# A change to a kernel

A Trainium2 kernel in raw Bass. Each change is traced through the code before it is run; then its result is given, and at the end why.

## The inputs

From the reference program:

~~~python
D_MODEL = 1024
BATCH = 1
SEQ = 256
DEPTH = 1
DEC_BATCH = 1
DEC_SEQ = 1024
PAST_LEN = 256
GRID_W = 64
N_DIR = 2
HG_WIDTH = 512
HG_HEADS = 4
HG_DK = 128
HG_DV = HG_WIDTH // HG_HEADS
HG_CHUNK = 16
LRU_WIDTH = 512
LRU_BLOCKS = 8
LRU_BLOCK = LRU_WIDTH // LRU_BLOCKS
LRU_C = 8.0
CONV_W = 4
CONV_LEFT = 2
D_FF = 4 * D_MODEL
EPS = 1e-6
POS_BASE = 10000.0
HG_QF = N_DIR * HG_HEADS * HG_DK
SPLITS = (HG_QF, 2 * HG_QF, 2 * HG_QF + HG_WIDTH, 2 * HG_QF + 2 * HG_WIDTH,
          2 * HG_QF + 2 * HG_WIDTH + LRU_WIDTH)
IN_COLS = 2 * HG_QF + 2 * HG_WIDTH + 2 * LRU_WIDTH
MIX_WIDTH = HG_WIDTH + LRU_WIDTH
kernel_name = "hybrid_hgrn2_rglru_diffusion_step"
_drawn_inputs = setup_inputs
def setup_inputs(seed: int = 0) -> dict:
    key = jax.random.key(seed)
    ks = jax.random.split(key, 26)
    def nrm(k, shape, s):
        return jax.random.normal(k, shape, jnp.float32) * s
    a8 = jax.random.uniform(ks[20], (DEPTH, N_DIR, LRU_WIDTH), jnp.float32, minval=0.9, maxval=0.999)
    a = a8 ** (1.0 / LRU_C)
    lam = jnp.log(a) - jnp.log1p(-a)
    return {
        'x_prompt': nrm(ks[0], (BATCH, SEQ, D_MODEL), 1.0),
        'x_sample': nrm(ks[1], (DEC_BATCH, DEC_SEQ, D_MODEL), 1.0),
        'c': nrm(ks[2], (DEC_BATCH, D_MODEL), 1.0),
        'state_hgrn': nrm(ks[3], (DEC_BATCH, DEPTH, N_DIR, HG_HEADS, HG_DK, HG_DV), 0.3),
        'state_rglru': nrm(ks[4], (DEC_BATCH, DEPTH, N_DIR, LRU_WIDTH), 0.5),
        'c_ctx': nrm(ks[5], (D_MODEL,), 1.0),
        'w_ada': nrm(ks[6], (DEPTH, D_MODEL, 6 * D_MODEL), 0.5 * D_MODEL ** -0.5),
        'b_ada': nrm(ks[7], (DEPTH, 6 * D_MODEL), 0.02),
        'norm1_gain': 1.0 + nrm(ks[8], (DEPTH, D_MODEL), 0.02),
        'norm2_gain': 1.0 + nrm(ks[9], (DEPTH, D_MODEL), 0.02),
        'w_in': nrm(ks[10], (DEPTH, D_MODEL, IN_COLS), D_MODEL ** -0.5),
        'hg_lb_logits': nrm(ks[11], (DEPTH + 1, N_DIR, HG_HEADS, HG_DK), 0.5),
        'hg_norm_gain': 1.0 + nrm(ks[12], (DEPTH, HG_HEADS, HG_DV), 0.02),
        'conv_w': nrm(ks[13], (DEPTH, CONV_W, LRU_WIDTH), CONV_W ** -0.5),
        'conv_b': nrm(ks[14], (DEPTH, LRU_WIDTH), 0.02),
        'lru_wa': nrm(ks[15], (DEPTH, N_DIR, LRU_BLOCKS, LRU_BLOCK, LRU_BLOCK), LRU_BLOCK ** -0.5),
        'lru_ba': nrm(ks[16], (DEPTH, N_DIR, LRU_WIDTH), 0.02),
        'lru_wx': nrm(ks[17], (DEPTH, N_DIR, LRU_BLOCKS, LRU_BLOCK, LRU_BLOCK), LRU_BLOCK ** -0.5),
        'lru_bx': nrm(ks[18], (DEPTH, N_DIR, LRU_WIDTH), 0.02),
        'lru_lambda': lam,
        'w_out': nrm(ks[21], (DEPTH, MIX_WIDTH, D_MODEL), MIX_WIDTH ** -0.5),
        'w_ff1': nrm(ks[22], (DEPTH, D_MODEL, D_FF), D_MODEL ** -0.5),
        'w_ff2': nrm(ks[23], (DEPTH, D_FF, D_MODEL), D_FF ** -0.5),
        'final_gain': 1.0 + nrm(ks[24], (D_MODEL,), 0.02),
    }
def setup_inputs(seed=0):
    import zlib
    import numpy as np
    out = dict(_drawn_inputs(seed))
    spreads = {}
    factors = {'state_hgrn': 64.0,
     'state_rglru': 3.594,
     'norm1_gain': 3.32,
     'norm2_gain': 18.345,
     'hg_norm_gain': 23.437,
     'lru_ba': 21.96,
     'lru_bx': 8.0,
     'final_gain': 24.529}
    for name, (base, spread) in spreads.items():
        noise = np.random.default_rng([zlib.crc32(name.encode()), seed]).standard_normal(out[name].shape)
        drawn = base * np.exp(spread * noise) if base else spread * noise
        out[name] = __import__('jax').numpy.asarray(drawn.astype(out[name].dtype))
    for name, factor in factors.items():
        out[name] = (out[name] * factor).astype(out[name].dtype)
    return out
~~~

## The kernel

This version passes the check below. Parts that the changes do not touch are left out, as marked.

~~~python
import concourse.bass as bass
from concourse import mybir
from contextlib import ExitStack
F32 = mybir.dt.float32
F32R = mybir.dt.float32r
I32 = mybir.dt.int32
ALU = mybir.AluOpType
ACT = mybir.ActivationFunctionType
P = 128
D_MODEL = 1024
CTX, LAT = 256, 1024
TOKENS = CTX + LAT
GRID_W = 64
KT = D_MODEL // P
IN_BLOCKS, FF_BLOCKS, ADA_BLOCKS = 32, 32, 48
# ... lines 16 to 25 left out
PER_HEAD = 8
# ... lines 27 to 42 left out
def ds(at, n=1):
    return bass.ds(at, n)
def peeled(eng, n, body):
    body(0)
    with eng.Fori(1, n) as i:
        body(i)
def first(i):
    return isinstance(i, int) and i == 0
# ... lines 51 to 53 left out
    eng.wait_ge(sem, value)
    eng.wait_ge(g.constants_ready, 1)
def exact_product(nc, out, w_hi, w_lo, x_hi, x_lo, start, stop):
# ... lines 57 to 62 stand in the diff
    ctx = ExitStack()
    with ctx:
        sem = lambda n: ctx.enter_context(nc.semaphore(n))
        cond = at(nc, "cond", [P, KT, 2], F32, 190)
        cond_s = g.cond_s
        ada_raw = at(nc, "ada_raw", [P, 4, D_MODEL], F32, 104)
        x_tok = at(nc, "x_tok", [P, 2, D_MODEL], F32, 164)
# ... lines 70 to 78 stand in the diff
        squared = [sem(f"squared{s}") for s in range(2)]
        added_up = [sem(f"added_up{s}") for s in range(2)]
        summed = [sem(f"summed{s}") for s in range(2)]
        mod_ready, setup = sem("mod_ready"), sem("setup")
        n_lat = LAT // (2 * P)
# ... lines 84 to 86 left out
        block = ctx.enter_context(nc.Block())
        @block.sync
        def _(sp):
            def load_x(i):
                for s in range(2):
                    sp.wait_ge(x_used[s], i + 1)
                    sp.dma_start(x_tok[:, s, :], a["x_sample"][ds((i * 2 + s) * P, P), :]).then_inc(x_in[s], 16)
            def load_ada(i):
                for j in range(4):
                    if not first(i):
                        sp.wait_ge(ada_used[j], i)
                    sp.dma_start(ada_raw[:, j, :], a["w_ada"][ds(i * 4 + j), :, :].rearrange("a p n -> p (a n)")
                                 ).then_inc(ada_in[j], 16)
            sp.dma_start(g.ident[:, :], a["ident"]).then_inc(consts_in, 16)
            sp.dma_start(x_tok[:, 0, :], a["x_prompt"][0:P, :]).then_inc(x_in[0], 16)
            sp.dma_start(x_tok[:, 1, :], a["x_prompt"][P:2 * P, :]).then_inc(x_in[1], 16)
            load_ada(0)
            load_x(0)
# ... lines 105 to 110 stand in the diff
            act.dma_start(pos[:, :], a["pos"]).then_inc(pos_in, 16)
            act.dma_start(g.vecs[:, :], a["vecs"]).then_inc(pos_in, 16)
            act.wait_ge(cond_in, 16)
            nc.scalar.activation(cond_s[:, :, :], cond[:, :, :], ACT.Silu).then_inc(cond_ready, 1)
            for s in range(2):
                act.wait_ge(x_moved[s], 2)
                nc.scalar.activation(sq[:, s, :, :], x[:, :, s * P:(s + 1) * P], ACT.Square).then_inc(squared[s], 1)
            with act.Fori(0, n_lat) as i:
                for s in range(2):
                    act.wait_ge(added_up[s], i + 1)
                    wait_apart(g, act, x_moved[s], i * 2 + 4)
                    nc.scalar.activation(sq[:, s, :, :], x[:, :, ds(CTX + (i * 2 + s) * P, P)], ACT.Square
                                         ).then_inc(squared[s], 1)
        @block.tensor
        def _(pe):
            pe.wait_ge(consts_in, 16)
            def turn(i):
                for s in range(2):
                    pe.wait_ge(x_in[s], i * 16 + 16)
                    if not first(i):
                        pe.wait_ge(x_moved[s], i * 2)
                    for f in range(KT):
                        last = nc.tensor.transpose(g.bank[2 * s + f // 4][:, (f % 4) * P:(f % 4 + 1) * P],
                                                   x_tok[:, s, f * P:(f + 1) * P], g.ident[:, :])
                    last.then_inc(x_used[s], 1)
            def sums(i):
                pe.wait_ge(g.constants_ready, 1)
                for s in range(2):
                    pe.wait_ge(added_up[s], i + 1)
# ... lines 140 to 158 stand in the diff
            nc.vector.memset(g.eps[:, :], EPS).then_inc(setup, 1)
            for s in range(CTX // P):
                dve.wait_ge(x_used[s], 1)
                for half in range(2):
                    nc.vector.tensor_copy(x[:, 4 * half:4 * half + 4, s * P:(s + 1) * P],
                                          g.bank[2 * s + half][:, :].rearrange("p (f t) -> p f t", f=4)
                                          ).then_inc(x_moved[s], 1)
            def add_up(i):
                for s in range(2):
# ... lines 168 to 170 left out
                    nc.vector.tensor_reduce(sq_sum[:, s, :], sq[:, s, :, :].rearrange("p k t -> p t k"),
                                            axis=mybir.AxisListType.X, op=ALU.add).then_inc(added_up[s], 1)
            add_up(0)
            dve.wait_ge(pos_in, 32)
            with dve.Fori(0, n_lat) as i:
                for s in range(2):
                    dve.wait_ge(x_used[s], i + 2)
                    for r in range(2):
                        nc.vector.tensor_tensor(
                            x[:, 0:4, ds(CTX + (i * 2 + s) * P + r * GRID_W, GRID_W)],
                            g.bank[2 * s][:, :].rearrange("p (f t) -> p f t", f=4)[:, :, r * GRID_W:(r + 1) * GRID_W],
                            pos_r[:, :, ds(i * 4 + s * 2 + r)].broadcast_to([P, 4, GRID_W]), ALU.add
                        ).then_inc(x_moved[s] if r else setup, 1)
                    nc.vector.tensor_tensor(
                        x[:, 4:8, ds(CTX + (i * 2 + s) * P, P)].rearrange("p f (r c) -> p f r c", r=2),
                        g.bank[2 * s + 1][:, :].rearrange("p (f r c) -> p f r c", f=4, r=2),
# ... lines 187 to 194 stand in the diff
            dve.wait_ge(mod_ready, 1)
            nc.vector.scalar_tensor_tensor(g.amp1[:, :, :], g.mod[:, 8:16, :], 1.0,
                                           g.v("norm1", 0, 8).unsqueeze(2).broadcast_to([P, 8, 2]), ALU.add, ALU.mult
                                           ).then_inc(mod_ready, 1)
            dve.wait_ge(mod_ready, 2)
class Norm:
    PAIRS = KT // 2
# ... lines 202 to 218 left out
    def sync(self, sp):
        for s in range(2):
            sp.dma_start(self.weights.raw[:, s, :], self.source[s, :, :]).then_inc(self.weights.raw_in[s], 16)
    def scalar(self, act):
        nc, g = self.nc, self.g
        nc.scalar.activation(self.root[:, :], g.bank[5][:, 0:CHUNKS], ACT.Sqrt, bias=g.eps[:, 0:1],
                             scale=1.0 / D_MODEL).then_inc(self.rooted, 1)
# ... lines 226 to 237 left out
    def tensor(self, pe):
        nc, g = self.nc, self.g
        pe.wait_ge(self.rstd_ready, 1)
        for b, (c0, kc) in enumerate(GROUPS):
            for c in range(kc):
                last = nc.tensor.matmul(g.bank[b][:, c * P:(c + 1) * P],
                                        self.rstd[:, c0 + c:c0 + c + 1].broadcast_to([P, P]), g.ident[:, :],
                                        start=True, stop=True)
            last.then_inc(self.spread, 1)
    def vector(self, dve):
# ... lines 248 to 251 left out
        def scale(i):
            for s in range(2):
                if not first(i):
                    dve.wait_ge(self.lo_done[s], i * len(SEGS))
                for t0, n, c in SEGS:
                    nc.vector.scalar_tensor_tensor(self.tmp[:, s, t0:t0 + n], self.part(self.x, i * 2 + s, t0, n),
                                                   self.gain_amp(i * 2 + s, c), self.rstd_all[:, t0:t0 + n],
                                                   ALU.mult, ALU.mult).then_inc(self.scaled[s], 1)
# ... lines 260 to 274 left out
    def first_products(self, pe, banks, signal):
# ... lines 276 to 278 left out
        for k in range(KT):
            self.wait_tile(pe, k)
            for s in range(2):
                for b, (t0, n) in enumerate(TOK_BLOCKS):
                    last = exact_product(nc, g.bank[banks[3 * s + b]][:, 0:n], w.hi[:, s, k * P:(k + 1) * P],
                                         w.lo[:, s, k * P:(k + 1) * P], g.h_hi[:, k, t0:t0 + n],
                                         g.h_lo[:, k, t0:t0 + n], k == 0, k == KT - 1)
                    if k == KT - 1:
                        last.then_inc(signal(s, b), 1)
def split_weights(nc, act, dve, i, s, ring):
    if act is not None:
# ... lines 290 to 292 left out
        nc.scalar.activation(ring.hi[:, s, :], ring.raw[:, s, :], ACT.Copy).then_inc(ring.hi_ready[s], 1)
# ... lines 294 to 297 left out
class Ring:
    def __init__(self, nc, name, kb, sem=None, raw_slots=2):
        if sem is not None:
            two = lambda n: [sem(f"{name}{n}{s}") for s in range(2)]
            self.raw_in, self.hi_ready, self.lo_ready, self.used = two("raw_in"), two("hi_ready"), two("lo_ready"), two("used")
        self.raw = at(nc, name + "raw", [P, raw_slots, D_MODEL], F32, kb)
# ... lines 304 to 320 left out
class Banks:
# ... lines 322 to 328 left out
        self.where, self.count = {}, dict.fromkeys(MIX_BANKS, 0)
# ... lines 330 to 337 left out
    def wait_free(self, eng, h, name):
        b, n = self.where[name]
        eng.wait_ge(self.free[b], h * self.count[b] + n + 1)
    def wait_full(self, eng, h, name):
        b, n = self.where[name]
        eng.wait_ge(self.full[b], h * self.count[b] + n + 1)
    def wait_read(self, eng, h, name):
        b, n = self.where[name]
        eng.wait_ge(self.free[b], h * self.count[b] + n + 2)
# ... lines 347 to 368 left out
def small_constants(nc, dve, g, small, done, from_act):
    count = [0]
    def link(ins):
        count[0] += 1
        ins.then_inc(done, 1)
        dve.wait_ge(done, count[0])
# ... lines 375 to 398 left out
def projections_and_mixers(nc, g, a):
    ctx = ExitStack()
    with ctx:
        ctx.enter_context(nc.cleanup_on_exit())
        sem = lambda n: nc.alloc_semaphore("mx_" + n)
        two = lambda n: [sem(f"{n}{s}") for s in range(2)]
        buf = lambda n, shape, kb, dt=F32: at(nc, "mx_" + n, shape, dt, kb)
        row = [P, TOKENS]
        norm = Norm(nc, g, sem, "norm1_", g.x_first, lambda k, c: g.amp1[:, ds(k), c], lambda k, c: g.m(k, c),
                    g.in_ring, a["w_in"])
# ... lines 409 to 415 stand in the diff
        k = [buf("k0", row, at_row(4)), buf("k1", row, at_row(5))]
        v = buf("v", row, at_row(6))
        scores = buf("scores", [P, CHUNKS, P], at_row(6))
        gate = buf("gate", row, at_row(7))
        v_tok = buf("v_tok", [P, CHUNKS, P], at_row(8))
        k_tok = [buf("k_tok0", [P, CHUNKS, P], at_row(9)), buf("k_tok1", [P, CHUNKS, P], at_row(10))]
        state = [buf("state0", [P, CHUNKS, P], at_row(11)), buf("state1", [P, CHUNKS, P], at_row(12))]
        lx, lg = buf("lx", row, at_row(13)), buf("lg", row, at_row(14))
# ... lines 424 to 436 left out
        small = buf("small", [P, 16, 8], 203)
        early_hi, early_lo = buf("early_hi", [P, 6, TOKENS], 0, F32R), buf("early_lo", [P, 6, TOKENS], 30, F32R)
        early_raw = buf("early_raw", [P, 6, TOKENS], 30)
        out_raw = buf("out_raw", [P, D_MODEL], 60)
        out_hi, out_lo = buf("out_hi", [P, 2, D_MODEL], 64, F32R), buf("out_lo", [P, 2, D_MODEL], 72, F32R)
        late_raw, late_w_lo = buf("late_raw", [P, KT, 2, P], at_row(0)), buf("late_w_lo", [P, KT, 2, P], at_row(0), F32R)
        late_w_hi = buf("late_w_hi", [P, KT, 2, P], at_row(0) + 8, F32R)
        late_hi = [buf("late_hi0", row, at_row(6), F32R), buf("late_hi1", row, at_row(4), F32R)]
# ... lines 445 to 451 stand in the diff
        const_in, states_in, lru_w_in = sem("const_in"), sem("states_in"), sem("lru_w_in")
        zeroed, states_zero, small_act, small_dve = sem("zeroed"), sem("states_zero"), sem("small_act"), sem("small_dve")
# ... lines 454 to 475 left out
        def turns(eng, project, mix, out):
            def turn(h, last):
                for u in range(SLOTS):
                    project(h, u, last)
                    if u < SLOTS - LEAD:
                        if not first(h):
                            mix(h - 1, u + LEAD)
                    else:
                        mix(h, u + LEAD - SLOTS)
# ... lines 485 to 491 left out
        block = ctx.enter_context(nc.Block())
        @block.sync
        def _(sp):
            def load_tile(h, t):
                sp.wait_ge(stored[t % 2], (h * (PER_HEAD // 2) + t // 2) * 16 + 16)
                sp.dma_start(tiles[t][:, :], g.proj[ds(h * PER_HEAD + t), :, :].rearrange("a p n -> p (a n)")
                             ).then_inc(tile_in[t], 16)
            def load_weights(h, j):
                s, i = j % 2, h * (PER_HEAD // 2) + j // 2
                if not first(i):
# ... lines 502 to 510 stand in the diff
                    if j + 2 < PER_HEAD:
# ... lines 512 to 518 stand in the diff
                    load_tile(h, T_F0)
                    if not first(h):
                        sp.wait_ge(head_stored, h * 16)
# ... lines 522 to 526 left out
            def mix(h, step):
# ... lines 528 to 544 left out
                if step == S_OUT2:
                    for d in range(DIRS):
                        bk.wait_read(sp, h, ("ds", d, 0))
# ... lines 548 to 553 left out
                if step == SLOTS - 1 and not is_last(h):
                    sp.wait_ge(tile_done, h + 1)
                    sp.dma_start(g.mix_out[ds(h + HEADS), :, :].rearrange("a p n -> p (a n)"), lg[:, :]
                                 ).then_inc(tile_stored, 16)
            def out(step):
                if step == LEAD:
                    sp.wait_ge(used[1], IN_BLOCKS // 2)
                    sp.wait_ge(head_stored, (HEADS - 1) * 16)
                    sp.wait_ge(tile_stored, (HEADS - 1) * 16)
                    sp.dma_start(out_raw[:, :], a["w_out"][0, :, :]).then_inc(out_in, 16)
# ... lines 564 to 571 stand in the diff
                                 ).then_inc(x_in[1], 16)
                for u in early_units(step):
                    m, b = divmod(u, 3)
                    if b == 0 and m + 1 < KT:
                        sp.wait_ge(out_lo_ready, m + 1)
                        sp.dma_start(out_raw[:, :], a["w_out"][m + 1, :, :]).then_inc(out_in, 16)
                if step == S_HEAD_SPLIT:
                    sp.wait_ge(head_done, HEADS)
                    for j, k in enumerate(LATE):
# ... lines 581 to 588 stand in the diff
            sp.wait_ge(zeroed, 1)
            turns(sp, project, mix, out)
            sp.wait_ge(tile_done, HEADS)
# ... lines 592 to 597 stand in the diff
                bk.wait_full(act, h, name)
                bk.read(nc.scalar.activation(out, g.bank[bk.bank(name)][:, 0:columns], ACT.Copy), name)
            def flat(t, c0, kc):
                return t[:, c0:c0 + kc, :].rearrange("p c k -> p (c k)")
            def project(h, u, last):
                j, b = divmod(u, 3)
                s, i = j % 2, h * (PER_HEAD // 2) + j // 2
                t0, n = TOK_BLOCKS[b]
                if b == 0 and not first(i):
                    act.wait_ge(stored[s], i * 16)
                if b < 2:
                    act.wait_ge(unit_full[b], h * PER_HEAD + j + 1)
# ... lines 610 to 612 left out
                if b == 2:
                    act.wait_ge(staged[s], i * 3 + 3)
                    act.dma_start(g.proj[ds(h * PER_HEAD + j), :, :].rearrange("a p n -> p (a n)"), stage[:, s, :]
                                  ).then_inc(stored[s], 16)
# ... lines 617 to 738 left out
            for s in range(2):
                act.wait_ge(stored[s], IN_BLOCKS // 2 * 16)
        @block.tensor
        def _(pe):
            def blocks(tensor, c, size, j):
                return tensor[:, c * P + size * j:c * P + size * j + size]
            def project(h, u, last):
# ... lines 746 to 748 left out
                if not (first(h) and u < 6):
# ... lines 750 to 755 left out
                    elif not first(i):
                        pe.wait_ge(staged[1], (i - 1) * 3 + b + 2)
                    for kt in range(KT):
                        ins = exact_product(nc, g.bank[u % 2][:, 0:n], ring.hi[:, s, kt * P:(kt + 1) * P],
                                            ring.lo[:, s, kt * P:(kt + 1) * P], g.h_hi[:, kt, t0:t0 + n],
# ... lines 761 to 771 stand in the diff
                    for j in range(4):
                        ins = nc.tensor.matmul(g.bank[bk.bank(name)][32 * j:32 * j + 32, c * 32:(c + 1) * 32],
                                               blocks(k[d], c, 32, j), blocks(q[d], c, 32, j), start=True, stop=True)
# ... lines 775 to 781 left out
            def mix(h, step):
# ... lines 783 to 828 left out
                if step in (S_ADD, S_ADD2):
                    for d, n in (STATE_ORDER[:4], STATE_ORDER[4:])[step - S_ADD]:
                        c0, kc = GROUPS[n]
                        name = ("ds", d, n)
                        bk.wait_read(pe, h, ("kt", d, n))
# ... lines 834 to 838 left out
                if step in (S_OUT, S_OUT2):
                    pe.wait_ge(placed, h + 1)
                    pe.wait_ge(states_in, h * 32 + 32)
                    for n in ((0,), (1, 2))[step - S_OUT]:
# ... lines 843 to 845 left out
                        bk.wait_read(pe, h, ("ds",) + ((1, 0), (1, 1), (0, 2))[n])
# ... lines 847 to 878 left out
            def out(step):
                for u in early_units(step):
                    m, b = divmod(u, 3)
                    t0, n = TOK_BLOCKS[b]
                    if u == 0:
                        pe.wait_ge(staged[1], IN_BLOCKS // 2 * 3)
# ... lines 885 to 909 left out
            pe.wait_ge(x_sq_added, KT - 1)
# ... lines 911 to 916 left out
        def _(dve):
            def project(h, u, last):
# ... lines 919 to 921 left out
                if u == 19:
                    if not first(h):
                        dve.wait_ge(tile_done, h)
                    for d in range(DIRS):
                        at_h = ds(h + 4 * d)
                        dve.wait_ge(sig_ready, h * 2 + d + 1)
                        nc.vector.tensor_scalar(k[d][:, :], f[d][:, :], neg_lb[:, at_h], one_lb[:, at_h],
                                                ALU.mult, ALU.add).then_inc(kf_ready, 1)
                        nc.vector.tensor_scalar(f[d][:, :], f[d][:, :], one_lb[:, at_h], lb[:, at_h],
                                                ALU.mult, ALU.add).then_inc(kf_ready, 1)
            def one_level(h, level):
                size = 2 ** level
                pairs = TOKENS // (2 * size)
                for d in range(DIRS):
# ... lines 936 to 941 left out
                    for t, half in ((q[d], 1 - d), (k[d], d)):
                        part = t[:, :].rearrange("p (n two b) -> p n two b", two=2, b=size)[:, :, half, :]
                        nc.vector.tensor_tensor(part, part, totals[:, :, 1 - half, 0:1].broadcast_to([P, pairs, size]),
                                                ALU.mult).then_inc(qk_ready, 1)
# ... lines 946 to 955 left out
            def states(h, order):
                for d, n in order:
                    name = ("ds", d, n)
                    bk.wait_full(dve, h, name)
                    if n:
                        before = [m for e, m in STATE_ORDER if e == d]
                        bk.wait_read(dve, h, ("ds", d, before[before.index(n) - 1]))
# ... lines 963 to 980 left out
            def convolve(h, taps):
                for tap in taps:
                    if tap == CONV_LEFT:
                        nc.vector.tensor_scalar(xc[:, :], lx[:, :], g.v("conv_w", h + 4 * tap), g.v("conv_b", h),
                                                ALU.mult, ALU.add).then_inc(conv, 1)
# ... lines 986 to 993 left out
            def scan(h, d):
                dve.wait_ge(gap_root, h * 2 + d + 1)
                dve.wait_ge(ix_ready, h * 2 + d + 1)
                nc.vector.tensor_tensor(ig[d][:, :], ig[d][:, :], sq[:, :], ALU.mult).then_inc(u_ready, 1)
# ... lines 998 to 1003 left out
            def mix(h, step):
                if step == S_SELF:
                    bk.wait_full(dve, h, ("diag",))
                    for d in range(DIRS):
                        dve.wait_ge(kf_ready, h * 4 + 2 * d + 2)
                        nc.vector.tensor_tensor(q[d][:, :], q[d][:, :], f[d][:, :], ALU.mult).then_inc(qk_ready, 1)
# ... lines 1010 to 1018 left out
                if step == S_KEYS:
                    nc.vector.tensor_copy(head_vecs[:, 0:4], g.vecs[:, VEC["ba"]:VEC["ba"] + 16].rearrange(
                        "p (n t) -> p n t", t=HEADS)[:, :, ds(h)].rearrange("p n a -> p (n a)")).then_inc(vecs_ready, 1)
# ... lines 1022 to 1039 left out
                if step == S_SPREAD:
# ... lines 1041 to 1049 left out
                    nc.vector.tensor_tensor(gate[:, :], o_gain[:, :], gate[:, :], ALU.mult).then_inc(head_done, 1)
                if step in (S_GATES + 1, S_GATES + 3):
# ... lines 1052 to 1054 left out
                    nc.vector.tensor_tensor(ig[d][:, :], ig[d][:, :], xc[:, :], ALU.mult).then_inc(ix_ready, 1)
# ... lines 1056 to 1062 left out
                if step == S_GATES + 5:
                    scan(h, 1)
                    dve.wait_ge(scanned, h * 7 + 4)
                    for d, t in ((0, CTX - 1), (1, 0)):
                        nc.vector.tensor_copy(new_lru[:, ds(h + 4 * d)], r[d][:, t:t + 1]).then_inc(scanned, 1)
                if step == S_GATES + 6:
                    dve.wait_ge(scanned, h * 7 + 6)
                    nc.vector.tensor_tensor(r[0][:, :], r[0][:, :], r[1][:, :], ALU.add).then_inc(scanned, 1)
                    dve.wait_ge(scanned, h * 7 + 7)
                    dve.wait_ge(lg_ready, h + 1)
                    nc.vector.tensor_tensor(lg[:, :], r[0][:, :], lg[:, :], ALU.mult).then_inc(tile_done, 1)
# ... lines 1074 to 1077 left out
            def add_to_x(u, bank, added):
                m, b = divmod(u, 3)
                t0, n = TOK_BLOCKS[b]
                xs = g.x[:, m, t0:t0 + n]
                nc.vector.scalar_tensor_tensor(xs, g.bank[bank][:, 0:n], g.m(16 + m, int(b > 0)), xs, ALU.mult, ALU.add
# ... lines 1083 to 1090 stand in the diff
                    dve.wait_ge(mod_done, 1)
                    nc.vector.scalar_tensor_tensor(g.amp2[:, :, :], g.mod[:, 32:40, :], 1.0,
                                                   g.v("norm2", 0, 8).unsqueeze(2).broadcast_to([P, 8, 2]),
                                                   ALU.add, ALU.mult).then_inc(mod_done, 1)
# ... lines 1095 to 1128 left out
            def add_squares(m):
# ... lines 1130 to 1132 left out
                nc.vector.tensor_tensor(sq_sum[:, :], sq_sum[:, :], x_sq[:, m % 2, :], ALU.add).then_inc(x_sq_added, 1)
# ... lines 1134 to 1140 left out
def mlp(nc, g, a):
    ctx = ExitStack()
    with ctx:
        sem = lambda n: ctx.enter_context(nc.semaphore("ff_" + n))
        two = lambda n: [sem(f"{n}{s}") for s in range(2)]
        norm = Norm(nc, g, sem, "norm2_", g.x, lambda k, c: g.amp2[:, ds(k), c], lambda k, c: g.m(24 + k, c),
# ... lines 1147 to 1157 left out
        DOWN_BANKS = 4
# ... lines 1159 to 1163 left out
        block = ctx.enter_context(nc.Block())
# ... lines 1165 to 1172 left out
        def _(sp):
            def load_up(p, s):
                if not first(p):
                    sp.wait_ge(up_lo[s], p)
                sp.dma_start(up.raw[:, s, :], a["w_ff1"][ds(p * 2 + s), :, :].rearrange("a p n -> p (a n)")
                             ).then_inc(up_in[s], 16)
            def load_down(p, s):
                if not (first(p) and s == 0):
                    sp.wait_ge(down_lo, p * 2 + s)
                sp.dma_start(down.raw[:, 0, :], a["w_ff2"][ds(p * 2 + s), :, :].rearrange("a p n -> p (a n)")
                             ).then_inc(down_in, 16)
            norm.sync(sp)
            for s in range(2):
                load_up(1, s)
            load_down(0, 0)
            load_down(0, 1)
            def step(p, parity):
                for s in range(2):
                    load_up(p + 2, s)
                for s in range(2):
                    load_down(p + 1, s)
            with sp.Fori(0, pairs - 2) as p:
                step(p, 0)
            for s in range(2):
                load_down(pairs - 1, s)
        def down_weights(p, s, act=None, dve=None):
            if act is not None:
# ... lines 1200 to 1202 left out
                nc.scalar.activation(down.hi[:, s, :], down.raw[:, 0, :], ACT.Copy).then_inc(down_hi, 1)
# ... lines 1204 to 1207 left out
        def hidden(p, parity, act=None, dve=None):
            for s in range(2):
                for b, (t0, n) in enumerate(TOK_BLOCKS):
                    at_n = (p * 2 + s) * 3 + b + 1
                    bank = g.bank[3 * s + b if first(p) else b][:, 0:n]
                    dst = (slice(None), 2 * parity + s, slice(t0, t0 + n))
                    if act is not None:
# ... lines 1215 to 1218 left out
                        nc.scalar.activation(hid_relu[dst], bank, ACT.Relu).then_inc(relu_ready, 1)
                        act.wait_ge(relu_ready, at_n)
                        nc.scalar.activation(hid_hi[dst], hid_relu[dst], ACT.Square).then_inc(hid_hi_ready, 1)
# ... lines 1222 to 1230 left out
        def _(act):
            norm.scalar(act)
            hidden(0, 0, act=act)
            for s in range(2):
                split_weights(nc, act, None, 1, s, up)
            def step(p, parity, last=False):
                for s in range(2):
                    down_weights(p, s, act=act)
                hidden(p + 1, 1 - parity, act=act)
                if not last:
                    for s in range(2):
                        split_weights(nc, act, None, p + 2, s, up)
            step(0, 0)
            step(1, 1)
            with act.Fori(1, (pairs - 2) // 2) as i:
                step(i * 2, 0)
                step(i * 2 + 1, 1)
            step(pairs - 2, 0, last=True)
            for s in range(2):
                down_weights(pairs - 1, s, act=act)
        @block.vector
        def _(dve):
            def add(p, units):
# ... lines 1254 to 1285 left out
        def _(pe):
            def up_product(p):
                for s in range(2):
                    pe.wait_ge(up_lo[s], p + 1)
                    for b, (t0, n) in enumerate(TOK_BLOCKS):
                        pe.wait_ge(hid_lo_ready, (p * 2 + s - 1) * 3 + b + 1)
                        for k in range(KT):
                            last = exact_product(nc, g.bank[b][:, 0:n], up.hi[:, s, k * P:(k + 1) * P],
                                                 up.lo[:, s, k * P:(k + 1) * P], g.h_hi[:, k, t0:t0 + n],
                                                 g.h_lo[:, k, t0:t0 + n], k == 0, k == KT - 1)
                        last.then_inc(up_used[s] if b == 2 else full[b], 1)
            def down_product(p, parity):
                pe.wait_ge(down_lo, p * 2 + 2)
                pe.wait_ge(hid_lo_ready, p * 6 + 6)
                for u in range(UNITS):
                    m, b = divmod(u, 3)
                    t0, n = TOK_BLOCKS[b]
                    if not (first(p) and u < DOWN_BANKS):
                        pe.wait_ge(unit_added[u % DOWN_BANKS], p * PER + u // DOWN_BANKS)
                    for s in range(2):
                        last = exact_product(nc, g.bank[3 + u % DOWN_BANKS][:, 0:n], down.hi[:, s, m * P:(m + 1) * P],
                                             down.lo[:, s, m * P:(m + 1) * P], hid_hi[:, 2 * parity + s, t0:t0 + n],
                                             hid_lo[:, 2 * parity + s, t0:t0 + n], s == 0, s == 1)
                    last.then_inc(unit_full[u % DOWN_BANKS], 1)
            norm.tensor(pe)
            norm.first_products(pe, range(6), lambda s, b: up_used[s] if b == 2 else full[b])
            def step(p, parity):
                up_product(p + 1)
                down_product(p, parity)
            over_pairs(pe, step)
            down_product(pairs - 1, 1)
def output(nc, g, a):
    ctx = ExitStack()
    with ctx:
        sem = lambda n: ctx.enter_context(nc.semaphore("y_" + n))
        two = lambda n: [sem(f"{n}{s}") for s in range(2)]
# ... lines 1322 to 1325 left out
        sums, total = at(nc, "y_sums", [P, 2, 2], F32, 180), at(nc, "y_total", [P, 2], F32, 181)
        root, rstd = at(nc, "y_root", [P, 2], F32, 182), at(nc, "y_rstd", [P, 2], F32, 183)
        gain_in = sem("gain_in")
        turned, squared, totalled, rooted, rstd_ready, scaled, stored = (
            two(n) for n in ("turned", "squared", "totalled", "rooted", "rstd_ready", "scaled", "stored"))
        turns = CHUNKS // 2
        block = ctx.enter_context(nc.Block())
        @block.tensor
        def _(pe):
            for c in range(CHUNKS):
                i, s = divmod(c, 2)
                if i:
                    pe.wait_ge(scaled[s], 2 * i)
                for f in range(KT):
                    last = nc.tensor.transpose(g.bank[2 * s + f // 4][:, (f % 4) * P:(f % 4 + 1) * P],
                                               g.x[:, f, c * P:(c + 1) * P], g.ident[:, :])
                last.then_inc(turned[s], 1)
        @block.scalar
        def _(act):
            def square(i, s):
                act.wait_ge(turned[s], i + 1)
                if not first(i):
                    act.wait_ge(totalled[s], i)
                for half in range(2):
                    nc.scalar.activation(squares[:, 2 * s + half, :], g.bank[2 * s + half][:, :], ACT.Square,
                                         accum_out=sums[:, s, half:half + 1]).then_inc(squared[s], 1)
            def sqrt(i, s):
                act.wait_ge(totalled[s], i + 1)
                nc.scalar.activation(root[:, s:s + 1], total[:, s:s + 1], ACT.Sqrt, bias=g.eps[:, 0:1],
                                     scale=1.0 / D_MODEL).then_inc(rooted[s], 1)
            def turn(i, last=False):
                square(i, 1)
                sqrt(i, 0)
                if not last:
                    square(i + 1, 0)
                sqrt(i, 1)
            square(0, 0)
            turn(0)
            with act.Fori(1, turns - 1) as i:
                turn(i)
            turn(turns - 1, last=True)
        @block.vector
        def _(dve):
            def add(i, s):
                dve.wait_ge(squared[s], i * 2 + 2)
                nc.vector.tensor_tensor(total[:, s:s + 1], sums[:, s, 0:1], sums[:, s, 1:2], ALU.add
                                        ).then_inc(totalled[s], 1)
            def scale(i, s):
                if not first(i):
                    dve.wait_ge(scaled[s], i * 2)
                dve.wait_ge(rooted[s], i + 1)
                nc.vector.reciprocal(rstd[:, s:s + 1], root[:, s:s + 1]).then_inc(rstd_ready[s], 1)
                if not first(i):
                    dve.wait_ge(stored[s], i * 16)
                dve.wait_ge(rstd_ready[s], i + 1)
                for half in range(2):
                    part = slice(half * half_d, (half + 1) * half_d)
                    nc.vector.scalar_tensor_tensor(y[:, s, part], g.bank[2 * s + half][:, :], rstd[:, s:s + 1],
                                                   gain[:, part], ALU.mult, ALU.mult).then_inc(scaled[s], 1)
            def turn(i, last=False):
                scale(i, 0)
                add(i, 1)
                scale(i, 1)
                if not last:
                    add(i + 1, 0)
            add(0, 0)
            dve.wait_ge(gain_in, 16)
            turn(0)
            with dve.Fori(1, turns - 1) as i:
                turn(i)
            turn(turns - 1, last=True)
        @block.sync
        def _(sp):
            sp.dma_start(gain[:, :], a["final_gain"].broadcast_to([P, D_MODEL])).then_inc(gain_in, 16)
            def store(i, dst):
                for s in range(2):
                    sp.wait_ge(scaled[s], i * 2 + 2)
                    sp.dma_start(dst(s), y[:, s, :]).then_inc(stored[s], 16)
            store(0, lambda s: a["y_prompt"][s * P:(s + 1) * P, :])
            with sp.Fori(1, turns) as i:
                store(i, lambda s: a["y_sample"][ds((i * 2 + s) * P - CTX, P), :])
            for s in range(2):
                sp.wait_ge(stored[s], 16 * turns)
def backbone_step(nc, a):
    g = Ctx()
    low = [BASE]
    def const(name, shape, dtype=F32):
        size = 4
        for n in shape[1:]:
            size *= n
        t = nc.alloc_sbuf_tensor_at(name, shape, dtype, offset=low[0])
        low[0] += (size + 31) // 32 * 32
        assert low[0] <= AREA
        return t
# ... lines 1420 to 1425 stand in the diff
    g.x = at(nc, "x", [P, KT, TOKENS], F32, 80)
    g.x_first = at(nc, "x_first", [P, KT, TOKENS], F32, 124)
    g.proj = nc.dram_tensor("proj", [IN_BLOCKS, P, TOKENS], F32, kind="Internal").ap()
    g.mix_out = nc.dram_tensor("mix_out", [KT, P, TOKENS], F32, kind="Internal").ap()
    g.x_scratch = nc.dram_tensor("x_scratch", [P, KT * TOKENS], F32, kind="Internal").ap()
    def v(name, i, n=1):
        return g.vecs[:, ds(VEC[name] + i, n)]
# ... lines 1433 to 1435 left out
    with ctx:
        g.constants_ready = ctx.enter_context(nc.semaphore("constants_ready"))
        g.bank = [ctx.enter_context(nc.psum_tensor(f"bank{b}", [P, 512], F32)) for b in range(8)]
        sem = lambda n: ctx.enter_context(nc.semaphore(n))
# ... lines 1440 to 1497 left out
~~~

## The check

Each version is built for the chip and then run in the instruction-level simulator with its race detector on. The run must end, and the outputs must be finite and agree with the reference within bounds. A version can fail by a data race, a semaphore race, a deadlock, NaN or inf, wrong values, a read of memory that it has not written, or a refusal by the build. The simulator fills memory that was never written with NaN and refuses most reads of bytes that still belong to an earlier tile.

## Change 1, to the kernel above

~~~diff
--- before.py
+++ after.py
@@ -57,6 +57,29 @@
     nc.tensor.matmul(out, w_lo, x_hi, start=start, stop=False)
     nc.tensor.matmul(out, w_hi, x_lo, start=False, stop=False)
     return nc.tensor.matmul(out, w_hi, x_hi, start=False, stop=stop)
+FOLD_STEPS = 7
+def modulation_by_fold(nc, pool, g, raw, product, acc, i, step, acc_used, done):
+    tiles_before, uses_before = i
+    count = tiles_before * FOLD_STEPS
+    n = 0
+    for c, dst in enumerate((product, raw)):
+        nc.gpsimd.tensor_tensor(dst.rearrange("p (k n) -> p k n", k=KT), raw.rearrange("p (k n) -> p k n", k=KT),
+                                g.cond_s[:, :, c:c + 1].broadcast_to([P, KT, P]), ALU.mult).then_inc(step, 1)
+        n += 1
+        for half in (4 * P, 2 * P):
+            pool.wait_ge(step, count + n)
+            nc.gpsimd.tensor_tensor(dst[:, 0:half], dst[:, 0:half], dst[:, half:2 * half], ALU.add).then_inc(step, 1)
+            n += 1
+        if c == 0 and not first(uses_before):
+            pool.wait_ge(acc_used, uses_before)
+        pool.wait_ge(step, count + n)
+        nc.gpsimd.tensor_tensor(acc[:, c, :], dst[:, 0:P], dst[:, P:2 * P], ALU.add).then_inc(done if c else step, 1)
+        n += 1
+    assert n == FOLD_STEPS + 1
+def modulation_sum(nc, g, acc, column):
+    for c in range(2):
+        last = nc.tensor.matmul(column(c), acc[:, c, :], g.ones[:, 0:1], start=True, stop=True)
+    return last
 def at(nc, name, shape, dtype, kb):
     return nc.alloc_sbuf_tensor_at(name, shape, dtype, offset=AREA + int(kb * KB))
 def modulation_and_input(nc, g, a):
@@ -70,9 +93,12 @@
         sq = at(nc, "x_sq", [P, 2, KT, P], F32, 172)
         pos = at(nc, "pos", [P, POS_COLS], F32, 180)
         sq_sum = at(nc, "x_sq_sum", [P, 2, P], F32, 182)
+        product = at(nc, "fold_product", [P, D_MODEL], F32, 183)
+        acc = at(nc, "fold_acc", [P, 2, 2, P], F32, 187)
         consts_in, pos_in, cond_in, cond_ready = sem("consts_in"), sem("pos_in"), sem("cond_in"), sem("cond_ready")
         ada_in = [sem(f"ada_in{j}") for j in range(4)]
         ada_used = [sem(f"ada_used{j}") for j in range(4)]
+        fold_step, acc_used = sem("fold_step"), [sem(f"acc_used{j}") for j in range(2)]
         x_in = [sem(f"x_in{s}") for s in range(2)]
         x_used = [sem(f"x_used{s}") for s in range(2)]
         x_moved = [sem(f"x_moved{s}") for s in range(2)]
@@ -105,6 +131,15 @@
             with sp.Fori(1, n_lat) as i:
                 load_x(i)
                 load_ada(i)
+        @block.gpsimd
+        def _(pool):
+            pool.wait_ge(cond_ready, 1)
+            def fold(i):
+                for j in range(2):
+                    pool.wait_ge(ada_in[2 + j], i * 16 + 16)
+                    modulation_by_fold(nc, pool, g, ada_raw[:, 2 + j, :], product[:, :], acc[:, j, :, :],
+                                       (i * 2 + j, i), fold_step, acc_used[j], ada_used[2 + j])
+            peeled(pool, n_lat, fold)
         @block.scalar
         def _(act):
             act.dma_start(cond[:, :, :], a["cond"]).then_inc(cond_in, 16)
@@ -140,19 +175,29 @@
                     nc.tensor.matmul(g.bank[5][:, ds(i * 2 + s)], sq_sum[:, s, :], g.ones[:, 0:1],
                                      start=True, stop=True).then_inc(summed[s], 1)
             def modulation(i):
-                for j in range(4):
+                for j in range(2):
                     pe.wait_ge(ada_in[j], i * 16 + 16)
                     for k in range(KT):
                         last = nc.tensor.matmul(g.bank[4][:, ds((i * 4 + j) * 2, 2)], ada_raw[:, j, k * P:(k + 1) * P],
                                                 cond_s[:, k, :], start=(k == 0), stop=(k == KT - 1))
                     last.then_inc(ada_used[j], 1)
+            def folded(i):
+                for j in range(2):
+                    pe.wait_ge(ada_used[2 + j], i + 1)
+                    modulation_sum(nc, g, acc[:, j, :, :], lambda c: g.bank[4][:, ds((i * 4 + 2 + j) * 2 + c)]
+                                   ).then_inc(acc_used[j], 1)
             turn(0)
             sums(0)
             pe.wait_ge(cond_ready, 1)
-            with pe.Fori(0, n_lat) as i:
+            turn(1)
+            modulation(0)
+            sums(1)
+            with pe.Fori(1, n_lat) as i:
                 turn(i + 1)
+                folded(i - 1)
                 modulation(i)
                 sums(i + 1)
+            folded(n_lat - 1)
         @block.vector
         def _(dve):
             nc.vector.memset(g.ones[:, :], 1.0).then_inc(g.constants_ready, 1)
@@ -187,8 +232,9 @@
                         pos_c[:, :, :].unsqueeze(2).broadcast_to([P, 4, 2, GRID_W]), ALU.add
                     ).then_inc(x_moved[s], 1)
                 add_up(i + 1)
-            for j in range(4):
+            for j in range(2):
                 dve.wait_ge(ada_used[j], n_lat)
+                dve.wait_ge(acc_used[j], n_lat)
             nc.vector.tensor_tensor(g.mod[:, 0:16, :], g.bank[4][:, 0:32].rearrange("p (j c) -> p j c", c=2),
                                     g.v("b_ada", 0, 16).unsqueeze(2).broadcast_to([P, 16, 2]), ALU.add
                                     ).then_inc(mod_ready, 1)
@@ -409,7 +455,7 @@
         ring, spilled = g.in_ring, sem("spilled")
         raw_in, lo_ready, used = ring.raw_in, ring.lo_ready, ring.used
         stage = buf("stage", [P, 2, TOKENS], 104)
-        ada_raw = buf("ada_raw", [P, 2, D_MODEL], 114)
+        ada_raw, product = buf("ada_raw", [P, D_MODEL], 114), buf("fold_product", [P, D_MODEL], 118)
         at_row = lambda i: 122 + 5 * i
         q = [buf("q0", row, at_row(0)), buf("q1", row, at_row(2))]
         f = [buf("f0", row, at_row(1)), buf("f1", row, at_row(3))]
@@ -445,7 +491,8 @@
         x_sq, sq_sum = buf("x_sq", [P, 2, TOKENS], at_row(8)), buf("sq_sum", row, at_row(10))
         late_lo = [buf("late_lo0", row, at_row(7), F32R), buf("late_lo1", row, at_row(14), F32R)]
         lb, one_lb, neg_lb = (small[:, i, :] for i in range(3))
-        ada_in, ada_used, stored = two("ada_in"), two("ada_used"), two("stored")
+        ada_in, fold_step, acc_ready, acc_used = sem("ada_in"), sem("fold_step"), sem("acc_ready"), sem("acc_used")
+        stored = two("stored")
         unit_full, staged, mod_done = two("unit_full"), two("staged"), sem("mod_done")
         bk = Banks(sem)
         tile_in = {t: sem(f"tile_in{t}") for t in tiles}
@@ -502,9 +549,11 @@
                     sp.wait_ge(lo_ready[s], i)
                     sp.dma_start(ring.raw[:, s, :], a["w_in"][ds(i * 2 + s), :, :].rearrange("a p n -> p (a n)")
                                  ).then_inc(raw_in[s], 16)
-                    sp.wait_ge(ada_used[s], i)
-                sp.dma_start(ada_raw[:, s, :], a["w_ada"][ds(16 + i * 2 + s), :, :].rearrange("a p n -> p (a n)")
-                             ).then_inc(ada_in[s], 16)
+            def load_modulation(n):
+                if not first(n):
+                    sp.wait_ge(acc_ready, n)
+                sp.dma_start(ada_raw[:, :], a["w_ada"][ds(16 + n), :, :].rearrange("a p n -> p (a n)")
+                             ).then_inc(ada_in, 16)
             def project(h, u, last):
                 if u % 3 == 1:
                     j = u // 3
@@ -512,7 +561,11 @@
                         load_weights(h, j + 2)
                     elif not last:
                         load_weights(h + 1, j + 2 - PER_HEAD)
+                    if not (last and j == PER_HEAD - 1):
+                        load_modulation(h * PER_HEAD + j + 1)
                 if u == 11:
+                    if not first(h):
+                        bk.wait_full(sp, h - 1, ("out", 2))
                     load_tile(h, T_V)
                     load_tile(h, T_Q0)
                 if u == 13:
@@ -564,8 +617,8 @@
                 for i in {LEAD: (0, 1, 2), LEAD + 2: (3, 4, 5)}.get(step, ()):
                     sp.dma_start(early_raw[:, i, :], g.mix_out[EARLY[i], :, :]).then_inc(early_in[i], 16)
                 if step == LEAD + 2:
+                    sp.wait_ge(acc_ready, IN_BLOCKS)
                     for s in range(2):
-                        sp.wait_ge(ada_used[s], IN_BLOCKS // 2)
                         sp.wait_ge(stored[s], IN_BLOCKS // 2 * 16)
                     sp.dma_start(g.x[:, 0, :], g.x_scratch[:, 0:TOKENS]).then_inc(x_in[0], 16)
                     sp.dma_start(g.x[:, 1:KT, :].rearrange("p k t -> p (k t)"), g.x_scratch[:, TOKENS:KT * TOKENS]
@@ -581,8 +634,7 @@
                         sp.dma_start(late_raw[:, :, j, :], a["w_out"].rearrange("m p (k n) -> p m k n", k=KT)[:, :, k, :]
                                      ).then_inc(late_in, 16)
             norm.sync(sp)
-            load_weights(0, 0)
-            load_weights(0, 1)
+            load_modulation(0)
             sp.dma_start(masks[:, :, :], a["masks"]).then_inc(const_in, 16)
             sp.dma_start(g.x_scratch, g.x_first[:, :, :].rearrange("p k t -> p (k t)")).then_inc(spilled, 16)
             sp.wait_ge(spilled, 16)
@@ -592,6 +644,13 @@
             sp.dma_start(a["new_lru"], new_lru[:, :]).then_inc(lru_stored, 16)
             sp.wait_ge(lru_stored, 16)
             sp.wait_ge(last_stored, HEADS * 32)
+        @block.gpsimd
+        def _(pool):
+            def fold(n):
+                pool.wait_ge(ada_in, n * 16 + 16)
+                modulation_by_fold(nc, pool, g, ada_raw[:, :], product[:, :], g.fold_acc, (n, n), fold_step, acc_used,
+                                   acc_ready)
+            peeled(pool, IN_BLOCKS, fold)
         @block.scalar
         def _(act):
             def to_sbuf(h, name, out, columns):
@@ -761,11 +820,9 @@
                                             g.h_lo[:, kt, t0:t0 + n], kt == 0, kt == KT - 1)
                     ins.then_inc(used[s] if b == 2 else unit_full[b], 1)
                 if b == 2:
-                    pe.wait_ge(ada_in[s], i * 16 + 16)
-                    for kt in range(KT):
-                        ins = nc.tensor.matmul(g.bank[2][:, ds((i * 2 + s) * 2, 2)], ada_raw[:, s, kt * P:(kt + 1) * P],
-                                               g.cond_s[:, kt, :], start=(kt == 0), stop=(kt == KT - 1))
-                    ins.then_inc(ada_used[s], 1)
+                    pe.wait_ge(acc_ready, h * PER_HEAD + j + 1)
+                    modulation_sum(nc, g, g.fold_acc, lambda c: g.bank[2][:, ds((h * PER_HEAD + j) * 2 + c)]
+                                   ).then_inc(acc_used, 1)
             def square_scores(h, name):
                 d = name[2]
                 for c in range(CHUNKS):
@@ -1083,8 +1140,7 @@
                                                ).then_inc(added, 1)
             def out(step):
                 if step == LEAD:
-                    for s in range(2):
-                        dve.wait_ge(ada_used[s], IN_BLOCKS // 2)
+                    dve.wait_ge(acc_used, IN_BLOCKS)
                     nc.vector.tensor_tensor(g.mod[:, 16:48, :], g.bank[2][:, 0:64].rearrange("p (j c) -> p j c", c=2),
                                             g.v("b_ada", 16, 32).unsqueeze(2).broadcast_to([P, 32, 2]), ALU.add
                                             ).then_inc(mod_done, 1)
@@ -1420,6 +1476,7 @@
     g.ident, g.ones = const("ident_sb", [P, P]), const("ones", [P, P])
     g.vecs, g.eps, g.cond_s = const("vecs_sb", [P, NVEC]), const("eps", [P, 1]), const("cond_silu", [P, KT, 2])
     g.mod = const("mod", [P, ADA_BLOCKS, 2])
+    g.fold_acc = const("fold_acc_rest", [P, 2, P])
     g.amp1, g.amp2 = const("amp1", [P, KT, 2]), const("amp2", [P, KT, 2])
     g.h_hi = at(nc, "h_hi", [P, KT, TOKENS], F32R, 0)
     g.h_lo = at(nc, "h_lo", [P, KT, TOKENS], F32R, 40)
~~~

### Trace

1. The diff, hunk by hunk.
- New `modulation_by_fold` (GpSimd: multiplies and halving adds in `product`, `raw`, `acc`) and `modulation_sum` (two N=1 matmuls against `g.ones`).
- First phase buffers: `product` at 183, `acc` at 187, semaphores `fold_step`, `acc_used[2]`.
- New GpSimd block folding `ada_raw` slots 2 and 3.
- PE: `modulation` keeps j=0,1; `folded` adds bank 4 columns; iteration 0 is peeled.
- DVE waits `ada_used[0..1]` and `acc_used[0..1]`.
- Mixer phase: `ada_raw` is one slot at 114, `product` at 118; semaphores `ada_in`, `fold_step`, `acc_ready`, `acc_used`.
- SP: `load_modulation(n)`; a new `wait_full(sp, h - 1, ("out", 2))` at u=11; `acc_ready` before the `g.x` load; first loads replaced.
- Mixer GpSimd block, PE sum into bank 2, DVE wait on `acc_used`, and `g.fold_acc` of 1 KiB.

2. Count of `step`. For c=0: the multiply gives 1, the adds of 512 and 256 give 2 and 3, the `acc` add gives 4. For c=1: 5, 6, 7, and the eighth instruction increments `done`. So seven increments a tile, equal to `FOLD_STEPS`, and n ends at 8 as asserted. Tile 1 starts at count 7, waits 8, 9, 10, then 12, 13, 14. The counts hold.

3. Can a GpSimd instruction read unfinished data? Each add waits for the add or multiply before it. The c=1 multiply overwrites `raw` in place; the c=0 multiply that read it was waited at count+1. The c=0 `acc` add may overlap that multiply, but they touch `product`/`acc` against `raw`. The wait count+5 needs both. The next tile's multiply rewrites `product`, whose last reader was step count+4. Closed. All accesses stay in their own partition, so the Q7 cores exchange nothing.

4. Arithmetic. `product[p, k*128+n] = raw * cond[p,k,c]`; halving 1024 to 512 to 256 to 128 sums over k. The matmul of `acc[:, c, :]` (stationary, 128 columns) with ones `[P,1]` sums over p and gives `[128,1]` for column c. This is the old eight-matmul product, in fp32. GpSimd has only SBUF operands, and the Trainium skill's PSUM page forbids it PSUM alone. Each sum is start=True, stop=True; it clears the bank's bits and not its data, and no group is open across it, since PE issues the k loop of `modulation` whole.

5. First phase space. `sq` is 8 KiB at 172..180, `sq_sum` 1 KiB at 182..183, `product` 4 KiB at 183..187, `acc` 2 KiB at 187..189, and `cond` starts at 190. No overlap among the printed buffers. `g.fold_acc` adds 1024 bytes under `AREA`; `AREA` and `NVEC` are left out, so the total cannot be formed.

6. First phase order. PE runs turn 0, sums 0, turn 1, modulation 0, sums 1, then for i=1..3: turn i+1, folded(i-1), modulation(i), sums(i+1), then folded(3). The turns are 0..4 as before. `folded(0)` waits `ada_used[2+j] >= 1`, met by fold 0. Fold 1 waits `acc_used[j] >= 1`, met by folded(0). Fold 3 waits 3, met by folded(2). Does a cycle form with SP? `load_ada(2)` waits `ada_used[2] >= 2`, so fold 1, so folded(0), in PE iteration 1 behind turn(2). Turn(2) needs `x_in` 48, from `load_x(1)`, issued before `load_ada(1)`. No cycle; i=3 has the same shape.

7. Reloading a slot: `ada_used[2+j]` rises on the last add, which reads `raw`, and every earlier access was waited by GpSimd. PE reads both halves of `acc` after that rise, and the c=0 half was complete at count+5. DVE's read of bank 4 columns 0..31 waits for four modulations on j=0,1 and four `acc_used` on each j; the highest column is (12+3)*2+1=31. Closed. `g.cond_s` is covered by `pool.wait_ge(cond_ready, 1)`.

8. Mixer loads. The old calls `load_weights(0, 0)` and `(0, 1)` had i=0, so they loaded only modulation; `norm.sync` still loads the weights. `load_modulation(0)` comes first, then h*8+j+1 for all but the last block: 1..31, 32 tiles. `w_ada` index is 16+n. The raw slot is reloaded after `acc_ready >= n`, the completion of fold n-1.

9. Does the shorter lead deadlock? PE needs fold n at slot 3n+2; SP issues its load at slot 3n-2 after `acc_ready >= n`. Fold n-1 needs `acc_used >= n-1`, the sum of block n-2, PE slot 3n-4. For n=1: fold 0 needs nothing. For n=12 (h=1, j=4): SP slot 10 of head 1 waits fold 11, which needs the sum of block 10 at slot 8. For n=31: SP slot 19 waits on block 29, slot 17. SP waits only behind itself. The old wait on `ada_used[s] >= i` reached slot 3j+2, further ahead.

10. SP's other waits could still stand before a load. At u=13 it waits for tile `T_F0` to be stored. The load for block 6 now comes at slot 16, so a `T_F0` of 6 would close a cycle. The tile constants are left out, but DVE at u=19 waits on `sig_ready` derived from f, ahead of block 6's last unit at slot 20, which points to a smaller number.

11. The removed wait also ordered SP behind PE: at u=10 it asked for block 3 of this head, PE slot 11. Tile V loaded at u=11 shares row 6 with `scores`, which the out matmuls of head h-1 would read, and tile Q0 rewrites q0. The new `wait_full(sp, h - 1, ("out", 2))` restores this: out 2 comes last in `((0,), (1, 2))`, and the skill's TensorE page has matmuls complete in program order. For h=0 it is skipped.

12. Can that wait hang? At u=13 SP waits `head_stored >= h*16` for the previous head, whose store follows out and `head_done` and must lie at SP slot 12 or earlier. So PE reaches out 2 at slot 12 or before, needing of the modulation sums at most block 3's at slot 11, loaded at SP slot 7. No cycle on the printed lines. T_F0 is still behind `head_stored`; lines 522 to 526 hold further loads that are left out.

13. `g.x` at 80..120 overlaps `ada_raw` 114..118 and part of `product` 118..122. SP waits `acc_ready >= 32`, after which GpSimd has finished with both. PE's use of the ring for block 31 is covered by `stored` at 16*16 on each slot, since storing follows evacuation. `product` ends at 122 where row 0 begins; the old two-slot buffer had the same 8 KiB.

14. PE in the mixer waits `acc_ready >= n+1` before reading `g.fold_acc`; GpSimd rewrites it after `acc_used >= n`. Bank 2 columns run to 63, and DVE reads 0:64 after `acc_used >= 32`. The columns sit where the old ones did.

15. Weighing: no printed line shows a fault. The riskiest access is the V tile load over `scores` once the `ada_used` wait is gone, closed by `bk.wait_full(sp, h - 1, ("out", 2))`. What remains is hidden: later tile loads that leaned on the removed wait, and the room below `AREA`. The forecast is a pass.

Verdict before the run: it passes the check (chance of passing: 77 in 100).

### Result

The version passed the check.

## Why change 1 passed

A near version failed with a data race:

~~~text
RaceCondition: Single-core race (core 0)
WRITE(mx_v_658) without proper synchronization with prior op READ(mx_scores_659) which is PE instruction #1591, but this WRITE is only synchronized with PE instructions through #1590. The current op is SDMA packets on HWDGE queue of SP (qSPDynamicHW) engines 0,1,2,3,4,5,6,7,8,9,10,11,12,13,14,15 (#72 on engine 0).
Prior Instruction I-3792 :  PE Matmult wait:S[mx_bank_free6]>=R[PE_tmp_3789] out=[dt.float32@bank3_set:[[512, 128], [1, 128]]] in=[dt.float32@mx_scores_659_set+256:[[1280, 128], [1, 128]], dt.float32@mx_v_tok_661_set+256:[[1280, 128], [1, 128]]] start_tensor_calc=True stop_tensor_calc=False tile_size=(128, 128) tile_position=(0, 0) 
[cut]
~~~

From that version to this one:

~~~diff
--- before.py
+++ after.py
@@ -565,4 +565,6 @@
                         load_modulation(h * PER_HEAD + j + 1)
                 if u == 11:
+                    if not first(h):
+                        bk.wait_full(sp, h - 1, ("out", 2))
                     load_tile(h, T_V)
                     load_tile(h, T_Q0)
~~~

The easiest place to break was the reload of tile V. `v` and `scores` both stand at `at_row(6)`, so `load_tile(h, T_V)` at `u == 11` overwrites scores that PE reads in the out products of head h-1.

Before the change, `sp.wait_ge(ada_used[s], i)` ordered this without saying so. At u=10 it ran for j+2=5, so s=1 and i=4h+2. That value needed PE's modulation of block 3 in slot 11. The new `sp.wait_ge(acc_ready, n)` at u=10, with n=8h+4, needs fold 8h+3. That fold waits only for `acc_used` 8h+3, the sum of block 2 in PE slot 8. SP's guarantee about PE fell back three slots.

The near version lacked only `bk.wait_full(sp, h - 1, ("out", 2))`. Its message names the pair: WRITE of `mx_v_658` by an SP DMA against READ of `mx_scores_659` by PE #1591, with synchronization only through #1590. The added wait needs the last out product. The Trainium skill's TensorE page has matmuls complete in program order, so the earlier out reads have finished too. The deciding rule, that a write must be ordered after the earlier reader of the same bytes, comes from the message; the overlap comes from the code.

On a chip. No chip run of this version is shown, and a pass in the simulator leaves that open.

The trace in hindsight. The forecast was right. Step 11 decided it: it found that the removed wait had reached PE slot 11, named `scores` under `v`, and closed the access with the new line.

Step 10's ground for "a `T_F0` of 6 would close a cycle", the load for block 6 at slot 16, does not hold. PE issues block 6's products before block 6's sum, and block 5's sum uses a load issued at u=13 ahead of `load_tile`. On PE, storing tile 6 never needs the modulation load at u=16; tile 7 would be the first to need it.

Step 12 is false in "T_F0 is still behind `head_stored`". At `u == 13` SP calls `load_tile(h, T_F0)` before `sp.wait_ge(head_stored, h * 16)`, so that wait orders only what SP issues after it.

Step 10 also rested on left-out tile constants, and step 12 on a guess about where the head store and out 2 lie. The pass settles both hang doubts and the space doubt for the simulator and build.

To carry over. When a change moves work to another engine and replaces a completion wait, work out how far the old and new waits each reach on the reading engine. Then check every later DMA on that queue that overwrites aliased bytes.
